# A change to a kernel

A Trainium2 kernel in Tile. Each change is traced through the code before it is run; then its result is given, and at the end why.

## The inputs

From the reference program:

~~~python
D_MODEL = 1024
BATCH = 1
SEQ = 256
DEPTH = 2
GRID_W = 64
CTX_LEN = 256
D_MIX = D_MODEL
MIX_W = D_MIX // 4
EPS = 1e-6
GLA_HEADS = 4
GLA_DK = MIX_W // GLA_HEADS // 2
GLA_DV = MIX_W // GLA_HEADS
GLA_RANK = 16
GLA_GATE_NORM = 16.0
GLA_CHUNK = 16
RET_HEADS = 4
RET_DK = MIX_W // RET_HEADS
RET_DV = MIX_W // RET_HEADS
RET_CHUNK = 64
ROPE_BASE = 10000.0
S5_GROUP_CH = 16
S5_GROUPS = MIX_W // S5_GROUP_CH
S5_STATE = 64
DN_HEADS = 4
DN_DK = MIX_W // DN_HEADS
DN_DV = MIX_W // DN_HEADS
DN_CONV = 5
DN_CHUNK = 64
N_EXPERTS = 16
N_GROUPS = 4
EXPERTS_PER_GROUP = N_EXPERTS // N_GROUPS
TOP_K = 2
D_FF_EXPERT = D_MODEL // 2
N_MOD = 6
D_IN = sum(IN_SIZES)
F32 = jnp.float32
kernel_name = 'hybrid_dit_gla_ret_s5_gdn_moe'
~~~

The reference program's inputs, by name, type and shape:

~~~text
x: float32 [1, 256, 1024]
c: float32 [1, 1024]
ctx: float32 [1, 256, 1024]
c_ctx: float32 [1024]
w_ada: float32 [2, 1024, 6144]
b_ada: float32 [2, 6144]
norm_g: float32 [2, 2, 1024]
w_in: float32 [2, 1024, 3120]
w_out: float32 [2, 1024, 1024]
gla_gk_w: float32 [2, 2, 16, 128]
gla_gk_b: float32 [2, 2, 128]
ret_decay_logit: float32 [2, 2, 4]
s5_lambda_re: float32 [2, 2, 16, 64]
s5_lambda_im: float32 [2, 2, 16, 64]
s5_log_dt: float32 [2, 2, 16]
s5_b_re: float32 [2, 16, 64, 16]
s5_b_im: float32 [2, 16, 64, 16]
s5_c_re: float32 [2, 16, 16, 64]
s5_c_im: float32 [2, 16, 16, 64]
s5_d: float32 [2, 256]
s5_glu_w: float32 [2, 256, 256]
s5_glu_b: float32 [2, 256]
dn_conv_w: float32 [2, 5, 768]
dn_a_log: float32 [2, 2, 4]
dn_dt_bias: float32 [2, 2, 4]
router_w: float32 [1024, 16]
router_b: float32 [16]
moe_w_gate: float32 [2, 16, 1024, 512]
moe_w_up: float32 [2, 16, 1024, 512]
moe_w_down: float32 [2, 16, 512, 1024]
final_norm_g: float32 [1024]
~~~

## The kernel

This version passes the check below. Parts that the changes do not touch are left out, as marked.

~~~python
import numpy as np
import concourse.bass as bass
import concourse.tile as tile
from concourse import mybir
F32 = mybir.dt.float32
F32R = mybir.dt.float32r
BF16 = mybir.dt.bfloat16
I32 = mybir.dt.int32
AF = mybir.ActivationFunctionType
ALU = mybir.AluOpType
AX = mybir.AxisListType
PSUM = bass.MemoryType.PSUM
D = 1024
T = 512
LC = 256
EPS = 1e-6
FLOOR = -43.0
def shape_consts():
    c = {}
    p = np.arange(128)
    u, r = p[:, None], p[None, :]
    c["ident"] = (u == r).astype(np.float32)
# ... lines 23 to 68 left out
EARLY = ("ident", "eps", "ones", "pick")
class Consts:
    def __init__(self, nc, pool, src):
        self.nc, self.src, self.at = nc, src, {}
        blocks = self.blocks()
        widths = [sum(v.shape[1] for n, v in blocks.items() if (n in EARLY) == e) for e in (True, False)]
        self.t = [pool.tile([128, w], F32, name=f"consts{i}") for i, w in enumerate(widths)]
        at = [0, 0]
        for n, v in blocks.items():
            i = int(n not in EARLY)
            self.at[n] = (i, at[i], at[i] + v.shape[1])
            at[i] += v.shape[1]
    @staticmethod
    def blocks():
        b = shape_consts()
        return {n: b[n] for n in sorted(b, key=lambda n: n not in EARLY)}
    def load(self, i):
        a = self.t[0].shape[1]
        self.nc.sync.dma_start(self.t[i], self.src[:, a:] if i else self.src[:, :a])
    def __getitem__(self, k):
        i, a, b = self.at[k]
        return self.t[i][:, a:b]
    @staticmethod
    def array():
        return np.ascontiguousarray(np.concatenate(list(Consts.blocks().values()), axis=1).astype(np.float32))
class K:
    def __init__(self, tc, C, ps, u, sm, ring):
        self.tc, self.nc, self.C, self.ps, self.up, self.sm, self.rp = tc, tc.nc, C, ps, u, sm, ring
        self.eps = C["eps"]
        self.track = "a"
        self.cls, self.at, self.phase = 0, {}, 0
    def bank(self, name, track=None):
        t = track or self.track
        return self.ps.tile([128, 512], F32, name="ps_" + name, tag=t, bufs=BANKS[t])
    def u(self, name, n=1024, track=None):
        t = track or self.track
        return self.up.tile([128, 1024], F32, name=name, tag=t, bufs=TILES[t])[:, :n]
    def order(self, i):
        t = self.tc
        self.at[self.cls] = t.cur_priority
        self.cls = i = i + self.phase
        t.cur_priority = self.at.setdefault(i, 100000 * i)
    def ring(self, name="ring", which=0):
        return self.rp.tile([128, 2048], F32, name=name, tag=f"ring{which}", bufs=RINGS[which])
    def parts(self, src, name, track="w"):
        n = int(np.prod(src.shape[1:]))
        out = []
        for x in ("hi", "lo"):
            t = self.u(f"{name}_{x}", n, track).bitcast(F32R)[:src.shape[0]]
            if len(src.shape) == 3:
                t = t.rearrange("p (a n) -> p a n", a=src.shape[1])
            out.append(t)
        self.nc.scalar.activation(out[0], src, AF.Copy)
        self.nc.vector.tensor_tensor(out[1], src, out[0].bitcast(F32), ALU.subtract)
        return out
    def exp_ln(self):
        self.tc.keep_in_program_order(self.nc.scalar.preload_act_table_set("natural_log_exp_and_others"))
    def s(self, name, shape, bufs=1):
        return self.sm.tile(shape, F32, name=name, tag=name, bufs=bufs)
def sigmoid(nc, t):
    nc.scalar.activation(t, t, AF.Ln, bias=1.0)
    nc.scalar.activation(t, t, AF.Exp, scale=-1.0)
def gla(k, qT, kT, v, zT, gkw, t0):
    nc, C = k.nc, k.C
    nt = 4 - t0
    q0 = t0 * 128
    NQ = nt * 128
    la = k.u("gla_la").rearrange("p (t n) -> p t n", t=4)
    for half in range(2):
        lo = k.bank("gla")
# ... lines 139 to 165 left out
    S = [{}, {}]
# ... lines 167 to 170 left out
            nc.tensor.transpose(p[:, i * 128:(i + 1) * 128], ko[:, d, order[i]], C["ident"])
# ... lines 172 to 183 left out
    A = []
# ... lines 185 to 187 left out
    AD = k.u("gla_AD", 4 * nt * 32).rearrange("p (h t r) -> p h t r", h=4, t=nt)
# ... lines 189 to 220 left out
        xs = [level(lv) if lv > 1 else (qT, kT[:, q0:]) for lv in lvs]
# ... lines 222 to 267 left out
    return oT
def norm_gate(k, oT, gT, center=False):
    nc, C = k.nc, k.C
    n = oT.shape[-1]
# ... lines 272 to 289 left out
def ret(k, qT, kT, v, dlog, t0):
    nc, C = k.nc, k.C
    nt = 4 - t0
    NQ = nt * 128
# ... lines 294 to 319 left out
        pv = p.rearrange("p (a n) -> p a n", a=2)
        xs = x[:, :, o:o + 256]
# ... lines 322 to 327 left out
    for half in range(2):
# ... lines 329 to 333 left out
                nc.tensor.transpose(p[:, o:o + 128], kT[:, hp, tt * 128:(tt + 1) * 128], C["ident"])
        nc.scalar.activation(kr[:, 2 * half:2 * half + 2].rearrange("p t n -> p (t n)"), p, AF.Copy)
    S = [{}, {}]
# ... lines 337 to 357 left out
    A = []
# ... lines 359 to 396 left out
def tri_inverse(nc, N, G, X, P):
    def view(t, row, col, n, nr, ncol, step):
        return bass.AP(tensor=t.tensor, offset=t.offset + col * 32 + row,
                       ap=[list(t.ap[0]), [step, n], [32, ncol], [1, nr]])
    nc.vector.tensor_scalar(view(G, 1, 0, 16, 1, 1, 66), view(N, 1, 0, 16, 1, 1, 66), -1.0, None, op0=ALU.mult)
    for b in (2, 4, 8):
        nb = 16 // b
        step = 2 * b * 33
        C, A = view(N, b, 0, nb, b, b, step), view(G, 0, 0, nb, b, b, step)
        B, O = view(G, b, b, nb, b, b, step), view(G, b, 0, nb, b, b, step)
# ... lines 407 to 416 left out
    def dot(eng, out, left, right, nr, ncol, nk, scratch):
        pv = scratch[:, :ncol * nr * nk].rearrange("p (c r k) -> p c r k", c=ncol, r=nr)
        eng.tensor_tensor(pv, left.rearrange("p k r -> p r k")[:, None].to_broadcast([128, ncol, nr, nk]),
                          right[:, :, None].to_broadcast([128, ncol, nr, nk]), ALU.mult)
        if eng is nc.vector:
            eng.tensor_reduce(out, pv, op=ALU.add, axis=AX.X)
        else:
            while nk > 2:
                nk //= 2
                eng.tensor_tensor(pv[:, :, :, :nk], pv[:, :, :, :nk], pv[:, :, :, nk:2 * nk], ALU.add)
            eng.tensor_tensor(out, pv[:, :, :, 0], pv[:, :, :, 1], ALU.add)
# ... lines 428 to 434 left out
def dn(k, dram, xs, cw, gab, prm, t0):
    nc, C = k.nc, k.C
    nt = 4 - t0
    NQ = nt * 128
# ... lines 439 to 474 left out
    rows = []
    for y in (yk, yv):
        r = k.u("dn_rows")
        for half in range(2):
# ... lines 479 to 483 left out
                    nc.tensor.transpose(p[:, o:o + 128], y[:, hp, tt * 128:(tt + 1) * 128], C["ident"])
# ... lines 485 to 502 left out
    pv = p[:, :64].rearrange("p (a t n) -> p a t n", a=2, t=4)
# ... lines 504 to 511 left out
    be = k.s("dn_be", [128, 4, 8])
# ... lines 513 to 526 left out
        pv = p.rearrange("p (q r) -> p q r", q=16)
        nc.tensor.matmul(pv, C["ident"], C["dn_m" + fb][:, None].to_broadcast([128, 16, 32]), start=True, stop=False)
# ... lines 529 to 562 left out
    k.track = "a"
    N, G = k.u("dn_N"), k.u("dn_G")
# ... lines 565 to 567 left out
    X = k.u("dn_X", 512)
    P = [p[:, i:i + 1024] for p in (k.ring("dn_P", 1), k.ring("dn_P", 1)) for i in (0, 1024)]
# ... lines 570 to 587 left out
    wt, u0, KO = [], [], []
    ke = k.ring("dn_ke", 1)
    KE, KO0 = (ke[:, i:i + 1024].rearrange("p (t h n) -> p t h n", t=4, h=4) for i in (0, 1024))
    for d in range(2):
        f = slice(4 * d, 4 * d + 4)
        VB = vr if d else k.u("dn_VB").rearrange("p (t h n) -> p t h n", t=4, h=4)
        KO.append(kr if d else KO0)
        for out, src, fac, eng in ((KE, kr, eg[:, 0], nc.vector), (VB, vr, be, nc.gpsimd), (KO[d], kr, eg[:, 1], nc.gpsimd)):
# ... lines 596 to 606 left out
        for half in range(2):
# ... lines 608 to 650 left out
    for n in range(16):
        for d in range(2):
# ... lines 653 to 655 left out
            S = sbd[d][n % 2]
# ... lines 657 to 698 left out
    yield oT
def cmul(nc, eng, o, a, b, tmp, neg_im=False):
    eng.tensor_tensor(o[0], a[0], b[0], ALU.mult)
    eng.tensor_tensor(tmp, a[1], b[1], ALU.mult)
    eng.tensor_tensor(o[0], o[0], tmp, ALU.subtract)
    eng.tensor_tensor(o[1], a[0], b[1], ALU.mult)
    eng.tensor_tensor(tmp, a[1], b[0], ALU.mult)
    if neg_im:
        nc.vector.scalar_tensor_tensor(o[1], o[1], -1.0, tmp, op0=ALU.mult, op1=ALU.subtract)
    else:
        eng.tensor_tensor(o[1], o[1], tmp, ALU.add)
def s5_steps(k, lam):
# ... lines 711 to 713 left out
    def w(i):
        return sm[:, i]
    TWO_PI = 6.283185307179586
# ... lines 717 to 754 left out
    for _ in range(3):
# ... lines 756 to 763 left out
def s5(k, dram, dramk, st, get, bc, dskip, gw, gb, t0):
    nc, C = k.nc, k.C
# ... lines 766 to 770 left out
    k.track = "b"
# ... lines 772 to 778 left out
        hi = [pw[:, i, n:n + 1].to_broadcast([128, n, 16]) for i in range(2)]
# ... lines 780 to 783 left out
        pv = pw[:, i].rearrange("p n g -> p g n")
# ... lines 785 to 795 left out
    def spread(eng, name, h, src, a0, pp, neg):
        gs = slice(8 * h, 8 * h + 8)
        o = [k.u(name).rearrange("p (g t c) -> p g t c", g=8, t=8) for _ in range(2)]
        tm = k.u("s5_tm").rearrange("p (g t c) -> p g t c", g=8, t=8)
        cmul(nc, eng, o, [src[:, a0 + i, gs, None].to_broadcast([128, 8, 8, 16]) for i in range(2)],
             [pp[:, i, gs, :, None].to_broadcast([128, 8, 8, 16]) for i in range(2)], tm, neg_im=neg)
        return o
    def matrices(h):
        F = spread(e, "s5_F", h, bbv, 0, pin, False)
        inj = []
        for i in range(2):
            o = k.u("s5_inj")
            for q in range(2):
                p = k.bank("s5_inj")
                for g in range(4):
                    nc.tensor.transpose(p[:, g * 128:(g + 1) * 128], F[i][:, 4 * q + g].rearrange("p t c -> p (t c)"),
                                        C["ident"])
                nc.scalar.activation(o[:, q * 512:(q + 1) * 512], p, AF.Copy)
            inj.append(o.rearrange("p (g n) -> p g n", g=8))
        E = spread(v, "s5_E", h, bcv, 2, pout, True)
        kk = k.u("s5_kk", 480).rearrange("p (s l c) -> p s l c", s=2, l=15)
        pf, pb = ([k.bank("s5_kk")[:, :480].rearrange("p (s l c) -> p s l c", s=2, l=15) for _ in range(2)])
        for s in range(2):
            for q in range(4):
                g = 8 * h + 4 * s + q
                g8 = 4 * s + q
                qs = slice(32 * q, 32 * q + 16)
                for i in range(2):
                    nc.tensor.matmul(pf[qs, s, 8:15], bbv[f, i, g], E[i][f, g8, 0:7], start=i == 0, stop=i == 1)
# ... lines 825 to 828 left out
        for q in range(4):
            qs = slice(32 * q, 32 * q + 16)
            nc.scalar.activation(kk[qs, :, 7:], pf[qs, :, 7:], AF.Copy)
            nc.scalar.activation(kk[qs, :, :7], pb[qs, :, :7], AF.Copy)
            v.tensor_tensor(kk[qs, :, 7], kk[qs, :, 7], dskip[qs, 2 * h:2 * h + 2], ALU.add)
        dv = dramk[h].rearrange("c (s q) n -> q c s n", q=4)
        for q in range(4):
            nc.sync.dma_start(dv[q], kk[32 * q:32 * q + 16].rearrange("p s l c -> p s (l c)"))
        Tm = k.u("s5_T").rearrange("p (g n) -> p g n", g=8)
        for s in range(8):
            nc.sync.dma_start(Tm[16 * s:16 * s + 16], dramk[h][:, :, (7 - s) * 16:(15 - s) * 16])
        return inj, E, Tm
    M0 = matrices(0)
    W = [k.u("s5_W").rearrange("p (g n) -> p g n", g=16) for _ in range(2)]
    R = k.u("s5_R")
# ... lines 844 to 854 left out
    yield
    k.track = "b"
    su = get()
    d0 = dram[0].rearrange("(s c) (h g n) -> h s g c n", s=8, h=2, g=8)
    for h in range(2):
        for s in range(8):
            nc.sync.dma_start(d0[h, s], su[:, h, s])
    u = k.u("s5_u")
    nc.sync.dma_start(u, dram[0])
    u = u.rearrange("p (g n) -> p g n", g=16)
    y = None
    for h in range(2):
        inj, E, Tm = M0 if h == 0 else matrices(1)
        hs = slice(8 * h, 8 * h + 8)
        I = k.u("s5_I").rearrange("p (a g n) -> p a g n", a=2, g=8)
        for i in range(2):
# ... lines 871 to 883 left out
        v.tensor_tensor(I[:, 0], I[:, 0], t[:, 0], ALU.add)
        v.tensor_tensor(I[:, 1], I[:, 1], t[:, 1], ALU.subtract)
        for i in range(2):
            v.tensor_tensor_scan(t[:, i].rearrange("p g n -> p (g n)"), R[:, 512 * h:512 * h + 512],
# ... lines 888 to 891 left out
        e.tensor_tensor(t[:, 1], w[0], t[:, 1], ALU.mult)
        for i, op in ((0, ALU.subtract), (1, ALU.add)):
            v.tensor_tensor(w[i][f, :, 1:], t[f, i, :, :63], I[f, i, :, :63], op)
            x, y1, z1 = (a.rearrange("p g (e n) -> p g e n", e=2) for a in (w[i][b], t[b, i], I[b, i]))
# ... lines 896 to 902 left out
        pv = p[:, :8 * nch].rearrange("p (g n) -> p g n", g=8)
        for g in range(8):
            gg = 8 * h + g
            nc.tensor.matmul(pv[:, g], Tm[:, g], u[:, gg, c0:], start=True, stop=False)
            for i in range(2):
                nc.tensor.matmul(pv[:, g], E[i][:, g].rearrange("p t c -> p (t c)"), W[i][:, gg, c0:], start=False,
                                 stop=i == 1)
        nc.scalar.activation(y[:, hs], pv, AF.Copy)
    z = k.u("s5_z", 16 * nch).rearrange("p (g n) -> p g n", g=16)
    nc.scalar.activation(z, y, AF.Square)
    v.tensor_scalar(z, z, 0.044715, 1.0, op0=ALU.mult, op1=ALU.add)
    v.tensor_tensor(z, z, y, ALU.mult)
    g2 = 2.0 * float(np.sqrt(2.0 / np.pi))
    v.tensor_scalar(z, z, FLOOR / g2, None, op0=ALU.max)
    nc.scalar.activation(z, z, AF.Exp, scale=-g2)
    sigmoid(nc, z)
    e.tensor_tensor(y, y, z, ALU.mult)
    nc.sync.dma_start(dram[1][:, :16 * nch], y)
    yield
    k.track = "b"
    d1 = dram[1][:, :16 * nch].rearrange("(s c) (h g n) -> h s g c n", s=8, h=2, g=8)
    yt = k.u("s5_yt", 16 * nch).rearrange("p (h s n) -> p h s n", h=2, s=8)
    for h in range(2):
        for s in range(8):
            nc.sync.dma_start(yt[:, h, s], d1[h, s])
    gw = gw()
    n = 8 * nch
    out = k.u("s5_out", 2 * n).rearrange("p (a n) -> p a n", a=2)
    for o in range(2):
        p = k.bank("s5_glu")
        for h in range(2):
            nc.tensor.matmul(p[:, :n], gw[:, h, o * 128:(o + 1) * 128], yt[:, h].rearrange("p s n -> p (s n)"),
                             start=h == 0, stop=h == 1)
        x = k.u("s5_e", n)
        v.tensor_scalar(x, p[:, :n], gb[:, o:o + 1], FLOOR, op0=ALU.add, op1=ALU.max)
        nc.scalar.activation(x, x, AF.Exp, scale=-1.0)
        sigmoid(nc, x)
        v.tensor_tensor(out[:, o].rearrange("p (n s) -> p s n", s=8), yt[:, o], x.rearrange("p (s n) -> p s n", s=8),
                        ALU.mult)
    yield out
SECTIONS = dict(gq=(0, 128), gk=(128, 256), gv=(256, 512), gg=(512, 768), gz=(768, 800), rq=(800, 1056), rk=(1056, 1312),
                rv=(1312, 1568), rg=(1568, 1824), su=(1824, 2080), dq=(2080, 2336), dk=(2336, 2592), dv=(2592, 2848),
                dg=(2848, 3104), ab=(3104, 3120))
LOADS = (("dk",), ("dv",), ("dq",), ("gz", "ab"), ("gv",), ("gq", "gk"), ("su",), ("rk",), ("rq",), ("rv",), ("gg",), ("dg",),
         ("rg",))
CAPS = (128, 96)
PARTS = ((6, 6, 0), (6, 2, 0))
VIA = 15
KEPT = ("gz", "gv", "gqk", "rk", "rv", "rq", "gg", "dg", "rg")
def width(load):
    return sum(SECTIONS[n][1] - SECTIONS[n][0] for n in load)
def small_params(a):
    def per_part(x):
        x = np.asarray(x)
        return np.moveaxis(x.reshape(-1, 128), 1, 0)
    def everywhere(x):
        x = np.asarray(x).reshape(1, -1)
        return np.broadcast_to(x, (128, x.size))
    blocks = {}
    if a is None:
        z = np.zeros
        a = dict(b_ada=z((2, 6144)), norm_g=z((2, 2, 1024)), final_norm_g=z(1024), c=z((1, 1024)), c_ctx=z(1024),
                 s5_lambda_re=z((2, 2, 16, 64)), s5_lambda_im=z((2, 2, 16, 64)), s5_log_dt=z((2, 2, 16)),
                 s5_d=z((2, 256)), s5_glu_b=z((2, 256)), ret_decay_logit=z((2, 2, 4)), dn_dt_bias=z((2, 2, 4)),
                 dn_a_log=z((2, 2, 4)), dn_conv_w=z((2, 5, 768)), router_b=z(16), router_w=z((1024, 16)))
    blocks["b_ada"] = per_part(a["b_ada"])
    blocks["norm_g"] = per_part(a["norm_g"])
    blocks["final_g"] = per_part(a["final_norm_g"])
    blocks["c"] = np.concatenate([per_part(a["c"])[:, :, None], per_part(a["c_ctx"])[:, :, None]], 2).reshape(128, 16)
    lam = [np.asarray(a[n]).transpose(1, 3, 0, 2) for n in ("s5_lambda_re", "s5_lambda_im")]
    lam.append(np.repeat(np.asarray(a["s5_log_dt"]).transpose(1, 0, 2)[:, None], 64, 1))
    blocks["lam"] = np.stack(lam, 2).reshape(128, 96)
    for i in range(2):
        d = np.zeros((4, 32, 4, 16), np.float32)
        dd = np.asarray(a["s5_d"])[i].reshape(4, 4, 16)
        for c in range(16):
            d[:, c, :, c] = dd[:, :, c].T
        blocks[f"skip{i}"] = d.reshape(128, 64)
        blocks[f"glu_b{i}"] = per_part(np.asarray(a["s5_glu_b"])[i])
        dl = np.asarray(a["ret_decay_logit"])[i]
        blocks[f"ret{i}"] = np.concatenate(
            [everywhere(dl), np.repeat(dl.reshape(2, 2, 2).transpose(2, 0, 1).reshape(2, 4), 64, 0)], 1)
        blocks[f"dn{i}"] = np.concatenate([everywhere(np.asarray(a["dn_dt_bias"])[i]),
                                           everywhere(np.asarray(a["dn_a_log"])[i])], 1)
        blocks[f"cw{i}"] = np.asarray(a["dn_conv_w"])[i].T.reshape(6, 128, 5).transpose(1, 0, 2).reshape(128, 30)
    blocks["router_b"] = everywhere(a["router_b"])
    w = np.zeros((128, 8, 32), np.float32)
# ... lines 990 to 992 left out
def arrays(a):
# ... lines 994 to 999 left out
    w = a["w_in"].reshape(2, 8, 128, 3120)
    for j, load in enumerate(LOADS):
        cols = np.concatenate([w[..., SECTIONS[n][0]:SECTIONS[n][1]] for n in load], -1)
        out[f"w_in{j}"] = cols.transpose(0, 2, 1, 3).reshape(2, 128, -1)
# ... lines 1004 to 1006 left out
    d = a["moe_w_down"].reshape(32, 4, 128, 2, 512).transpose(0, 3, 2, 1, 4).reshape(32, 2, 128, 2048)
    out["w_moe"] = np.concatenate([g, u, d], 1)
    gk = np.zeros((2, 33, 256), np.float32)
    gk[:, :16, :128] = a["gla_gk_w"][:, 0]
# ... lines 1011 to 1014 left out
    for n in ("s5_b_re", "s5_b_im"):
        bc.append(np.tile(a[n].transpose(0, 2, 1, 3).reshape(2, 64, 256), (1, 2, 1)))
    for n in ("s5_c_re", "s5_c_im"):
        bc.append(np.tile(a[n].transpose(0, 3, 1, 2).reshape(2, 64, 256), (1, 2, 1)))
# ... lines 1019 to 1021 left out
def mods(k, P, sc, w, mod, layer, part):
    nc, C = k.nc, k.C
# ... lines 1024 to 1033 left out
    nc.vector.tensor_tensor(mod[:, 4 * part:4 * part + 4], q[:, :8].rearrange("p (a b) -> p a b", b=2),
                            P["b_ada"][:, o:o + 4][:, :, None].to_broadcast([128, 4, 2]), ALU.add)
def rstd(k, xT, lo, hi):
    nc, C = k.nc, k.C
    n = hi - lo
    p = k.bank("rstd")
    for r in range(4):
        sq = k.u("sq", 2 * n).rearrange("p (a n) -> p a n", a=2)
        nc.scalar.activation(sq, xT.t[r].rearrange("p (a n) -> p a n", a=2)[:, :, lo:hi], AF.Square)
        for e in range(2):
            j = 2 * (r % 2) + e
# ... lines 1045 to 1053 left out
class Rows:
    def __init__(self, k, name, n, track="w", dt=F32):
        self.n, self.per = n, 1024 // n
        self.t = [k.u(name, track=track).bitcast(dt) for _ in range(8 // self.per)]
    def __call__(self, i, a=0, b=None):
        o = (i % self.per) * self.n
        return self.t[i // self.per][:, o + a:o + (self.n if b is None else b)]
def modulate(k, xT, g, mod, shift, lo, parts):
    nc = k.nc
    n = T - lo
    A = k.s("mod_A", [128, 8, 2], bufs=2)
    nc.vector.scalar_tensor_tensor(A, mod[:, 8 * shift + 8:8 * shift + 16], 1.0, g[:, :, None].to_broadcast([128, 8, 2]),
                                   op0=ALU.add, op1=ALU.mult)
    r = rstd(k, xT, lo, T)
    out = [Rows(k, "h_hi", n, dt=F32R), Rows(k, "h_lo", n, dt=F32R)] if parts else Rows(k, "h2", n)
    for i in range(8):
        h = k.u("h", n) if parts else out(i)
        (nc.gpsimd if i % 2 else nc.vector).tensor_tensor(h, xT(i, lo), r, ALU.mult)
        for s in range(2):
            a, b = (0, LC) if s else (LC, T)
            if a >= lo:
                c = slice(a - lo, b - lo)
                if s:
                    nc.vector.tensor_scalar(h[:, c], h[:, c], A[:, i, s:s + 1], mod[:, 8 * shift + i, s:s + 1],
# ... lines 1078 to 1081 left out
        if parts:
            nc.scalar.activation(out[0](i), h, AF.Copy)
            nc.vector.tensor_tensor(out[1](i), h, out[0](i).bitcast(F32), ALU.subtract)
    return out
def product3(nc, p, x, w, i, n, step=512):
    m = p.shape[-1]
    for a, b in ((0, 0), (0, 1), (1, 0)):
        for o in range(0, m, step):
            c = slice(o, min(o + step, m))
            nc.tensor.matmul(p[:, c], x[a], w[b][:, c], start=i + a + b + o == 0, stop=i == n - 1 and a == 1,
                             skip_group_check=True)
def project(k, hT, w, load, t0, take, ready=()):
# ... lines 1094 to 1096 left out
    def parts(src):
        if ready:
            return ready.pop(0)
        k.order(0)
        q = k.parts(src, "wi")
        k.order(2)
        return q
    def done(*a):
        k.order(0)
        take(*a)
        k.order(2)
    if name in ("gv", "rv"):
        ws = []
# ... lines 1110 to 1137 left out
def mixers(k, I, P, S, modulated, load_w, between, layer):
    nc, C = k.nc, k.C
    t0 = 2 * layer
    NQ = T - t0 * 128
# ... lines 1142 to 1153 left out
                nc.tensor.transpose(p[:, t * 16:(t + 1) * 16], z[32:48, t * 128:(t + 1) * 128], C["ident"][32:48, 32:48])
# ... lines 1155 to 1177 left out
    def proj(name, w=None, ready=()):
        j = [name in load for load in LOADS].index(True)
        project(k, hT, load_w(j) if w is None else w, LOADS[j], t0, take, ready)
    def kept(name, n=1024):
        t = k.u("k_" + name, n)
        nc.sync.dma_start(t, keep[name][:, :n])
        return t
    def two(t):
        return t.rearrange("p (a n) -> p a n", a=2)
    def four(t):
        return t.rearrange("p (t n) -> p t n", t=4)
    def s5_in():
        return got["su"].rearrange("p (h s n) -> p h s n", h=2, s=8)
    def glu_w():
        gw = k.u("glu_w", 512)
        nc.sync.dma_start(gw, I["glu_w"][layer])
        return gw.rearrange("p (h n) -> p h n", h=2)
# ... lines 1195 to 1199 left out
    k.track = "b"
# ... lines 1201 to 1221 left out
    k.track = "a"
# ... lines 1223 to 1230 left out
    k.track = "b"
# ... lines 1232 to 1239 left out
    k.order(4)
    k.track = "a"
    o = ret(k, two(kept("rq", 2 * NQ)), two(kept("rk")), four(kept("rv")), P[f"ret{layer}"], t0)
    o_ret = norm_gate(k, o, two(kept("rg", 2 * NQ)), center=True)
    k.order(6)
    return [o_gla, o_ret, o_s5, o_dn]
def out_project(k, ws, mix, xT, mod, t0):
    nc = k.nc
    q0 = t0 * 128
    for m in range(8):
        o = (m % 2) * 128
        q = k.parts(ws[m // 2][:, :, o:o + 128], "wo", "a")
        p = k.bank("out_project", "ap"[m % 2])[:, :T - q0]
        for i in range(8):
# ... lines 1254 to 1259 left out
def route(k, h2, P, nt, cap):
    nc, C = k.nc, k.C
    v = nc.vector
    buf = k.u("rt")
    x, sel, ms, oh1, oh2, rank, t = (buf[:, i * 64:i * 64 + nt * 16].rearrange("p (t e) -> p t e", t=nt)
                                     for i in range(7))
    rsel, cwo, cw = (k.s(n, [128, 4, 16])[:, :nt] for n in ("rt_rsel", "rt_cwo", "rt_cw"))
    nc.gpsimd.memset(ms, -1e30)
    p = k.bank("route")
    pv = p[:, :nt * 16].rearrange("p (t e) -> p t e", t=nt)
    rw = P["router_w"].rearrange("p (i e) -> p i e", i=8)
    q = k.bank("route")[:, :nt * 128]
    for i in range(8):
        j = i % 4
        nc.tensor.matmul(q[32 * j:32 * j + 32], rw[:, i], h2(i), start=i < 4, stop=i >= 4)
    s = k.u("rt_q", nt * 128)
    nc.scalar.activation(s, q, AF.Copy)
    for tt in range(nt):
        nc.tensor.matmul(pv[:, tt], s[:, tt * 128:(tt + 1) * 128], C["pick16"], start=True, stop=True)
    v.tensor_scalar(x, pv, FLOOR, None, op0=ALU.max)
    nc.scalar.activation(x, x, AF.Exp, scale=-1.0)
    v.tensor_scalar(x, x, 1.0, None, op0=ALU.add)
    v.reciprocal(x, x)
    v.tensor_tensor(sel, x, P["router_b"][:, None].to_broadcast([128, nt, 16]), ALU.add)
    pr = buf[:, 512:512 + nt * 24].rearrange("p (t g e) -> p t g e", t=nt, g=4)
    sv = sel.rearrange("p t (g e) -> p t g e", g=4)
    for i, (l, r) in enumerate(((sv[..., 0:2], sv[..., 2:4]), (sv[..., 0::2], sv[..., 1::2]),
                                (sv[..., 0:2], sv[..., 3:1:-1]))):
        v.tensor_tensor(pr[..., 2 * i:2 * i + 2], l, r, ALU.add)
# ... lines 1289 to 1291 left out
    def first_max(o, src, w):
        n = src.shape[-1]
        mb = m[:, :, None].to_broadcast([128, nt, n])
        v.tensor_reduce(m, src, op=ALU.max, axis=AX.X)
        v.tensor_tensor(o, src, mb, ALU.is_equal)
        v.tensor_tensor(o, o, w[:, None].to_broadcast([128, nt, n]), ALU.mult)
        v.tensor_reduce(m, o, op=ALU.max, axis=AX.X)
        v.tensor_tensor(o, o, mb, ALU.is_equal)
    g1 = k.s("rt_g1", [128, 4, 4])[:, :nt]
    first_max(g1, g, C["desc16"][:, 12:])
# ... lines 1302 to 1307 left out
    pv = k.bank("route")[:, :(nt + 1) * 16].rearrange("p (t e) -> p t e", e=16)
    nc.tensor.matmul(pv[:, :nt], C["before"], t, start=True, stop=False, skip_group_check=True)
    for tt in range(1, nt + 1):
        nc.tensor.matmul(pv[:, tt:], C["ones"], t[:, :nt + 1 - tt], start=False, stop=tt == nt, skip_group_check=True)
    v.scalar_tensor_tensor(rsel, t, -1e4, pv[:, :nt], op0=ALU.mult, op1=ALU.add)
    mx = k.s("rt_mx", [128, 1])
    mxi = k.sm.tile([128, 1], I32, name="rt_mxi", tag="rt_mxi", bufs=2)
# ... lines 1315 to 1319 left out
    e = k.s("rt_e", [128, 2, 4])[:, :, :nt]
    for i, oh in enumerate((oh1, oh2)):
        for o, src in ((r, rank), (s, x), (e, C["asc16"][:, None].to_broadcast([128, nt, 16]))):
            v.tensor_tensor(t, oh, src, ALU.mult)
# ... lines 1324 to 1328 left out
    wm = k.s("rt_wm", [128, 2, 4], bufs=2)[:, :, :nt]
    v.tensor_tensor(cw, oh1, s[:, 0, :, None].to_broadcast([128, nt, 16]), ALU.mult)
    v.tensor_tensor(t, oh2, s[:, 1, :, None].to_broadcast([128, nt, 16]), ALU.mult)
    v.tensor_tensor(cw, cw, t, ALU.add)
    v.scalar_tensor_tensor(cwo, rank, float(cap), cw, op0=ALU.is_ge, op1=ALU.mult)
    v.tensor_scalar(ok, r, float(cap), None, op0=ALU.is_lt)
    v.tensor_tensor(wm, s, ok, ALU.mult)
    v.tensor_scalar(r, r, float(cap - 1), None, op0=ALU.min)
    v.scalar_tensor_tensor(r, e, float(cap), r, op0=ALU.mult, op1=ALU.add)
    v.tensor_scalar(r, r, float(VIA * cap - 1), None, op0=ALU.min)
    v.scalar_tensor_tensor(wm, e, float(VIA), wm, op0=ALU.is_lt, op1=ALU.mult)
    slot = k.sm.tile([128, 2, 4], I32, name="rt_slot", tag="rt_slot", bufs=2)
    v.tensor_copy(slot[:, :, :nt], r)
    return rsel, slot, wm, cwo, mxi, cw
def moe(k, I, P, S, h2, xT, mod, load_e, between, layer):
    nc, C = k.nc, k.C
    cap = CAPS[layer]
    nt = 4 - 2 * layer
    q0 = T - nt * 128
    k.track = "b"
    rsel, slot, wm, cwo, mxi, cw = route(k, h2, P, nt, cap)
    hi, lo = [], []
    for t in range(nt):
        a, b = k.u("h2_hi", track="a"), k.u("h2_lo", track="a")
        hi.append(a.bitcast(F32R))
        lo.append(b.bitcast(F32R))
        for half in range(2):
            p = k.bank("moe", "a")
            for i in range(4):
                nc.tensor.transpose(p[:, i * 128:(i + 1) * 128], h2(4 * half + i, t * 128, (t + 1) * 128), C["ident"])
            c = slice(512 * half, 512 * half + 512)
            nc.scalar.activation(hi[t][:, c], p, AF.Copy)
            nc.vector.tensor_tensor(lo[t][:, c], p, a[:, c], ALU.subtract)
    def add(acc, t):
        c = q0 + t * 128
        s = 1 if c < LC else 0
        for half in range(2):
            p = k.bank("moe")
            for i in range(4):
                o = 512 * half + 128 * i
                nc.tensor.transpose(p[:, i * 128:(i + 1) * 128], acc[:, o:o + 128], C["ident"])
            for i in range(4):
                m = 4 * half + i
                x = xT(m, c, c + 128)
                nc.vector.scalar_tensor_tensor(x, p[:, i * 128:(i + 1) * 128], mod[:, 40 + m, s:s + 1], x, op0=ALU.mult,
                                               op1=ALU.add)
    def split_into(hi, lo, src):
        nc.scalar.activation(hi, src, AF.Copy)
        nc.vector.tensor_tensor(lo, src, hi.bitcast(F32), ALU.subtract)
    def split(w):
        qs = [k.parts(w[:, 1024 * i:1024 * i + 1024], "w") for i in range(2)]
        return [[x[:, 512 * i:512 * i + 512] for x in q] for q in qs for i in range(2)]
    def product(p, xs, ws, first, last):
        n = len(ws)
        for i, ((xh, xl), (wh, wl)) in enumerate(zip(xs, ws)):
            nc.tensor.matmul(p, xh, wh, start=first and i == 0, stop=False)
            nc.tensor.matmul(p, xh, wl, start=False, stop=False)
            nc.tensor.matmul(p, xl, wh, start=False, stop=last and i == n - 1)
    def gather(e):
        sel = k.u("sel", nt * 128).bitcast(F32R).rearrange("p (t s) -> p t s", t=nt)[:, :, :cap]
        nc.vector.tensor_tensor(sel, C["iota"][:, None, :cap].to_broadcast([128, nt, cap]),
                                rsel[:, :, e:e + 1].to_broadcast([128, nt, cap]), ALU.is_equal)
        xr = k.u("xr")
        for half in range(2):
            d = slice(512 * half, 512 * half + 512)
            p = k.bank("gather", "a")
            for t in range(nt):
                nc.tensor.matmul(p[:cap], sel[:, t], hi[t][:, d], start=t == 0, stop=False)
                nc.tensor.matmul(p[:cap], sel[:, t], lo[t][:, d], start=False, stop=t == nt - 1)
            if half:
                nc.vector.tensor_copy(xr[:cap, d], p[:cap])
            else:
                nc.scalar.activation(xr[:cap, d], p[:cap], AF.Copy)
        x = [k.u("xe").rearrange("p (i s) -> p i s", i=8)[:, :, :cap] for _ in range(2)]
        for half in range(2):
            p = k.bank("gather", "a")
            pv = p[:, :4 * cap].rearrange("p (i s) -> p i s", i=4)
            for i in range(4):
                o = 512 * half + 128 * i
                nc.tensor.transpose(pv[:, i], xr[:cap, o:o + 128], C["ident"][:cap, :cap])
            i = slice(4 * half, 4 * half + 4)
            nc.scalar.activation(x[0][:, i].bitcast(F32R), pv, AF.Copy)
            nc.vector.tensor_tensor(x[1][:, i].bitcast(F32R), pv, x[0][:, i], ALU.subtract)
        if e >= VIA:
            s = k.u("back", nt * 128).rearrange("p (t s) -> p t s", t=nt)[:, :, :cap]
            nc.vector.tensor_tensor(s, sel, cw[:, :, e:e + 1].to_broadcast([128, nt, cap]), ALU.mult)
            p = k.bank("back", "a")
            for t in range(nt):
                nc.tensor.transpose(p[:cap, t * 128:(t + 1) * 128], s[:, t], C["ident"])
            b = k.u("backT", nt * 256).bitcast(F32R).rearrange("p (a n) -> p a n", a=2)[:cap]
            split_into(b[:, 0], b[:, 1], p[:cap, :nt * 128])
            back.append(b)
        return [(x[0][:, i].bitcast(F32R), x[1][:, i].bitcast(F32R)) for i in range(8)]
    def into(xs, e, j):
        p = k.bank("up", "p")[:cap]
        for half in range(2):
            product(p, xs[4 * half:4 * half + 4], split(weight(e, j + half)), half == 0, half == 1)
        return p
    def weight(e, i):
        return load_e(e, i) if e else first[i]
    first = [load_e(0, i) for i in range(6)]
    Y = S["Y"][layer]
    back, before, ys = [], [], []
    xs = gather(0)
    pg, pu = into(xs, 0, 0), into(xs, 0, 2)
    n = nc.values_load(mxi[:1], min_val=0, max_val=T)
    with k.tc.If(n > cap):
        NT = nt * 128
        acc = [k.u("ov_acc") for _ in range(nt)]
        for a in acc:
            nc.gpsimd.memset(a, 0.0)
        with k.tc.For_i(0, 16, 1) as e:
            def weights(i):
                src = I["w_moe"][bass.ds(e + 16 * layer, 1), i].rearrange("a p n -> p (a n)")
                ws = [k.u("ov_w", track="w") for _ in range(2)]
                for h in range(2):
                    nc.sync.dma_start(ws[h], src[:, 1024 * h:1024 * h + 1024])
                return [w[:, o:o + 512] for w in ws for o in (0, 512)]
            ws = [weights(0) + weights(1), weights(2) + weights(3)]
            act = []
            for f in range(4):
                og, ou = k.bank("moe"), k.bank("moe")
                for w, p in zip(ws, (og, ou)):
                    for i in range(8):
                        nc.tensor.matmul(p[:, :NT], w[i][:, f * 128:f * 128 + 128], h2(i), start=i == 0, stop=i == 7)
                if f % 2 == 0:
                    act.append(k.u("ov_act"))
                a = act[-1][:, (f % 2) * NT:(f % 2 + 1) * NT]
                nc.scalar.activation(a, og[:, :NT], AF.Silu)
                nc.vector.tensor_tensor(a, a, ou[:, :NT], ALU.mult)
            for half in range(2):
                ws = weights(4 + half)
                for t in range(nt):
                    p = k.bank("moe")
                    for f in range(4):
                        o = (f % 2) * NT + t * 128
                        nc.tensor.matmul(p, act[f // 2][:, o:o + 128], ws[f], start=f == 0, stop=f == 3)
                    c = slice(512 * half, 512 * half + 512)
                    nc.vector.scalar_tensor_tensor(acc[t][:, c], p, cwo[:, t, 0:1], acc[t][:, c], op0=ALU.mult,
                                                   op1=ALU.add)
            tmp = k.s("ov_tmp", [128, 4, 16])[:, :nt]
            nc.vector.tensor_copy(tmp[:, :, :15], cwo[:, :, 1:])
            nc.vector.tensor_copy(cwo[:, :, :15], tmp[:, :, :15])
        for t in range(nt):
            add(acc[t], t)
    for e in range(16):
        if e:
            pu = into(xs, e, 2)
        act = k.u("act", 512)
        nc.scalar.activation(act[:cap], pg, AF.Silu)
        if e == 15:
            k.exp_ln()
        nc.vector.tensor_tensor(act[:cap], act[:cap], pu, ALU.mult)
        if e < 15:
            xs = gather(e + 1)
        p = k.bank("actT", "b")
        for f in range(4):
            nc.tensor.transpose(p[:, f * cap:(f + 1) * cap], act[:cap, f * 128:(f + 1) * 128], C["ident"][:cap, :cap])
        aT = k.u("actT").rearrange("p (a n) -> p a n", a=2)[:, :, :4 * cap]
        nc.scalar.activation(aT[:, 0].bitcast(F32R), p[:, :4 * cap], AF.Copy)
        nc.vector.tensor_tensor(aT[:, 1].bitcast(F32R), p[:, :4 * cap], aT[:, 0], ALU.subtract)
        ar = aT.bitcast(F32R)
        acts = [(ar[:, 0, f * cap:(f + 1) * cap], ar[:, 1, f * cap:(f + 1) * cap]) for f in range(4)]
        if e < 15:
            pg = into(xs, e + 1, 0)
        y = k.u("y")
        if e >= VIA:
            ys.append([x.bitcast(F32R)[:cap] for x in (y, k.u("y"))])
        for half in range(2):
            p = k.bank("down", "a")
            product(p[:cap], acts, split(weight(e, 4 + half)), True, True)
            c = slice(512 * half, 512 * half + 512)
            o = y[:cap, c]
            if e >= VIA:
                split_into(ys[-1][0][:, c], ys[-1][1][:, c], p[:cap])
            elif half:
                nc.vector.tensor_copy(o, p[:cap])
            else:
                nc.scalar.activation(o, p[:cap], AF.Copy)
        if e < VIA:
            nc.scalar.dma_start(Y[e * cap:(e + 1) * cap], y[:cap])
        if e == 15:
            k.order(7)
            between(PARTS[layer][2], True)
            k.order(6)
        if e == VIA - 1:
            for t in range(nt):
                ya, yb = k.u("ya", track="a"), k.u("yb", track="a")
                for i, o in ((0, ya), (1, yb)):
                    nc.gpsimd.indirect_dma_start(out=o, out_offset=None, in_=Y[:VIA * cap],
                                                 in_offset=bass.IndirectOffsetOnAxis(ap=slot[:, i, t:t + 1], axis=0))
                nc.scalar.activation(ya, ya, AF.Copy, scale=wm[:, 0, t:t + 1])
                nc.vector.scalar_tensor_tensor(ya, yb, wm[:, 1, t:t + 1], ya, op0=ALU.mult, op1=ALU.add)
                before.append(ya)
    ps = [k.bank("last", "aaaabbpp"[m])[:, :nt * 128] for m in range(8)]
    for m, p in enumerate(ps):
        for i in range(16 - VIA):
            for n, (u, w) in enumerate(((0, 0), (0, 1), (1, 0))):
                nc.tensor.matmul(p, ys[i][u][:, m * 128:(m + 1) * 128], back[i][:, w], start=i == 0 and n == 0, stop=False,
                                 skip_group_check=True)
    for t in range(nt):
        for m, p in enumerate(ps):
            nc.tensor.matmul(p[:, t * 128:(t + 1) * 128], before[t][:, m * 128:(m + 1) * 128], C["ident"], start=False,
                             stop=True, skip_group_check=True)
    for s in (1, 0):
        a, b = (0, LC) if s else (LC, T)
        if a >= q0:
            for m, p in enumerate(ps):
                x = xT(m, a, b)
                nc.vector.scalar_tensor_tensor(x, p[:, a - q0:b - q0], mod[:, 40 + m, s:s + 1], x, op0=ALU.mult,
                                               op1=ALU.add)
def trunk(tc, I, out):
    nc = tc.nc
    from contextlib import ExitStack
    with ExitStack() as st:
        pool = lambda n, b, **kw: st.enter_context(tc.tile_pool(name=n, bufs=b, **kw))
        pp, ring, u, sm = pool("pp", 1), pool("ring", 1), pool("u", 1), pool("sm", 1)
        ps, dr = pool("ps", 1, space=PSUM), pool("dr", 1, space=bass.MemoryType.DRAM)
        nc.scalar.preload_act_table_set("natural_log_exp_and_others")
        shapes = {n: x.shape[1] for n, x in small_params(None).items()}
        P, o = {}, 0
        pt = pp.tile([128, sum(shapes.values())], F32, name="params")
        nc.sync.dma_start(pt, I["params"])
        for n, w in shapes.items():
            P[n] = pt[:, o:o + w]
            o += w
        C = Consts(nc, pp, I["consts"])
        C.load(0)
        k = K(tc, C, ps, u, sm, ring)
        def load(src, n=2048, which=0):
            w = k.ring(which=which)
            nc.sync.dma_start(w[:, :n], src)
            return w
        def rows(src):
            x = Rows(k, "xT", T, "b")
            for i, t in enumerate(x.t):
                nc.sync.dma_start(t, src[:, 1024 * i:1024 * i + 1024])
            return x
        xT = rows(I["xT"])
        mod = [pp.tile([128, 48, 2], F32, name=f"mod{i}") for i in range(2)]
        S = dict(dram=[dr.tile([128, 1024], F32, name=f"scratch{i}") for i in range(4)],
                 dram5=[dr.tile([16, 8, 240], F32, name=f"scratch5{i}") for i in range(2)],
                 xT=dr.tile([128, 4096], F32, name="xT_kept"),
                 keep=[{n: dr.tile([128, 1024], F32, name=f"keep_{n}{i}") for n in KEPT} for i in range(2)],
                 Y=[dr.tile([VIA * CAPS[i], 1024], F32, name=f"Y{i}") for i in range(2)])
        S["s5"] = s5_steps(k, P["lam"].rearrange("p (a g) -> p a g", a=3))
        sc = pp.tile([128, 8, 32], F32, name="sc")
# ... lines 1576 to 1581 left out
        nc.vector.tensor_tensor(sc[:, :, :2], cv.rearrange("p (i s) -> p i s", s=2), cs.rearrange("p (i s) -> p i s", s=2),
                                ALU.mult)
        assert 4 + sum(map(sum, PARTS)) == 24
        todo = [(i, j) for i in range(2) for j in range(12)]
        def condition(first=False, both=False):
            i, j = todo.pop(0)
            src = [I["w_ada"][12 * i + j, h] for h in range(2)]
            if first and j == 3:
                w = [[k.u("w_ada", track="w") for _ in range(2)] for _ in src]
                for ts, x in zip(w, src):
                    for a, t in enumerate(ts):
                        nc.sync.dma_start(t, x[:, 1024 * a:1024 * a + 1024])
                w = [[t[:, o:o + 512] for t in ts for o in (0, 512)] for ts in w]
            else:
                w = [load(x, which=h * (first or both)) for h, x in enumerate(src)]
                w = [[t[:, 512 * i:512 * i + 512] for i in range(4)] for t in w]
            mods(k, P, sc, w, mod[i], i, j)
        for _ in range(4):
            condition(True)
        for layer in range(2):
# ... lines 1602 to 1604 left out
            def load_w(j):
                n = 8 * width(LOADS[j])
                return load(I[f"w_in{j}"][layer], n)[:, :n].rearrange("p (i n) -> p i n", i=8)
            def between(n, both=False):
                for _ in range(n):
                    condition(both=both)
            def modulated():
                k.track = "a"
                return modulate(k, xT, g[:, layer, 0], mod[layer], 0, 0, True)
            if layer:
                for i, t in enumerate(xT.t):
                    nc.sync.dma_start(S["xT"][:, 1024 * i:1024 * i + 1024], t)
            mix = mixers(k, I, P, S, modulated, load_w, between, layer)
            ws = [load(I["w_out"][4 * layer + i], which=i % 2).rearrange("p (i n) -> p i n", i=8) for i in range(4)]
            xT = rows(S["xT"] if layer else I["xT"])
            out_project(k, ws, mix, xT, mod[layer], t0)
            k.order(7)
            between(PARTS[layer][1], True)
            k.order(6)
            k.track = "a"
            h2 = modulate(k, xT, g[:, layer, 1], mod[layer], 3, t0 * 128, False)
            moe(k, I, P, S, h2, xT, mod[layer], lambda e, i: load(I["w_moe"][16 * layer + e, i], which=i % 2),
                between, layer)
        k.track = "b"
        r = rstd(k, xT, LC, T)
        for h in range(2):
# ... lines 1631 to 1635 left out
TILES = dict(a=8, b=12, w=12)
BANKS = dict(a=4, b=2, p=2)
RINGS = (3, 3)
def build(nc, shapes):
    I = {n: nc.dram_tensor("in_" + n, list(s), F32, kind="ExternalInput").ap() for n, s in shapes.items()}
    out = nc.dram_tensor("out", [128, 2048], F32, kind="ExternalOutput").ap()
    with tile.TileContext(nc, schedule_with_timeline_sim=True) as tc:
        trunk(tc, I, out)
def kernel(**inputs):
    import concourse.bacc as bacc
    from concourse.bass_utils import run_bass_kernel_spmd
    arr = arrays(inputs)
    nc = bacc.Bacc("TRN2", target_bir_lowering=False, num_devices=1)
    build(nc, {n: x.shape for n, x in arr.items()})
    r = run_bass_kernel_spmd(nc, [{"in_" + n: x for n, x in arr.items()}], core_ids=[0])
    o = r.results[0]["out"]
    return np.ascontiguousarray(o.reshape(128, 8, 256).transpose(2, 1, 0).reshape(1, 256, 1024))
~~~

## The check

Each version is built for the chip and then run in the instruction-level simulator with its race detector on. The run must end, and the outputs must be finite and agree with the reference within bounds. A version can fail by a data race, a semaphore race, a deadlock, NaN or inf, wrong values, a read of memory that it has not written, or a refusal by the build. The simulator fills memory that was never written with NaN and refuses most reads of bytes that still belong to an earlier tile. Tile gives a tile its slot at its first write; tiles of one tag take their slots in the order in which the code first writes them, while other ready work may be reordered; a deadlock over slots is found when the kernel is built. The race detector takes semaphore waits and drains, with what follows from them, as order. Queue order serves between TensorE's matmuls and transposes, except in the row-tile case below; on another engine it does not order a compute instruction's write after an earlier compute instruction's read, whatever the distance. It also counts as data races, when nothing orders them, two engines on one PSUM bank and 32-partition quadrant, reads included; two matmuls from different row tiles of one tiling mode into one bank and quadrant; and two Pool instructions in which different Q7 cores both read or both write the same 16 partitions, the cores being counted from each operand's start partition. A wait on an engine's compute instruction covers its earlier compute instructions. Most reads of SBUF or PSUM bytes last written under another tensor's name are refused, padding included.

## Change 1, to the kernel above

~~~diff
--- before.py
+++ after.py
@@ -946,8 +946,9 @@
 LOADS = (("dk",), ("dv",), ("dq",), ("gz", "ab"), ("gv",), ("gq", "gk"), ("su",), ("rk",), ("rq",), ("rv",), ("gg",), ("dg",),
          ("rg",))
 CAPS = (128, 96)
-PARTS = ((6, 6, 0), (6, 2, 0))
+PARTS = ((6, 8, 0), (4, 2, 0))
 VIA = 15
+XTAGS = (("w", "b"), ("a", "b"))
 KEPT = ("gz", "gv", "gqk", "rk", "rv", "rq", "gg", "dg", "rg")
 def width(load):
     return sum(SECTIONS[n][1] - SECTIONS[n][0] for n in load)
@@ -1385,40 +1386,37 @@
             nc.tensor.matmul(p, xh, wl, start=False, stop=False)
             nc.tensor.matmul(p, xl, wh, start=False, stop=last and i == n - 1)
     def gather(e):
-        sel = k.u("sel", nt * 128).bitcast(F32R).rearrange("p (t s) -> p t s", t=nt)[:, :, :cap]
-        nc.vector.tensor_tensor(sel, C["iota"][:, None, :cap].to_broadcast([128, nt, cap]),
-                                rsel[:, :, e:e + 1].to_broadcast([128, nt, cap]), ALU.is_equal)
-        xr = k.u("xr")
-        for half in range(2):
-            d = slice(512 * half, 512 * half + 512)
-            p = k.bank("gather", "a")
-            for t in range(nt):
-                nc.tensor.matmul(p[:cap], sel[:, t], hi[t][:, d], start=t == 0, stop=False)
-                nc.tensor.matmul(p[:cap], sel[:, t], lo[t][:, d], start=False, stop=t == nt - 1)
-            if half:
-                nc.vector.tensor_copy(xr[:cap, d], p[:cap])
+        sel = k.u("sel", 2 * nt * cap).bitcast(F32R).rearrange("p (t g s) -> p t g s", t=nt, g=2)
+        nc.vector.tensor_tensor(sel, C["iota"][:, None, None, :cap].to_broadcast([128, nt, 2, cap]),
+                                rsel[:, :, e:e + 2, None].to_broadcast([128, nt, 2, cap]), ALU.is_equal)
+        n = 2 * cap
+        xs = [k.u("xe", 4 * n, track=XTAGS[layer][e // 2 % 2]).bitcast(F32R) for _ in range(4)]
+        out = [[], []]
+        for m in range(8):
+            p = k.bank("gather", "a")[:, :2 * n]
+            for i, rows in enumerate((hi, lo)):
+                for t in range(nt):
+                    nc.tensor.matmul(p[:, i * n:(i + 1) * n], rows[t][:, m * 128:(m + 1) * 128],
+                                     sel[:, t].rearrange("p g s -> p (g s)"), start=t == 0, stop=t == nt - 1)
+            x = xs[m // 2][:, m % 2 * 2 * n:(m % 2 + 1) * 2 * n]
+            if m % 2:
+                nc.scalar.activation(x, p, AF.Copy)
             else:
-                nc.scalar.activation(xr[:cap, d], p[:cap], AF.Copy)
-        x = [k.u("xe").rearrange("p (i s) -> p i s", i=8)[:, :, :cap] for _ in range(2)]
-        for half in range(2):
-            p = k.bank("gather", "a")
-            pv = p[:, :4 * cap].rearrange("p (i s) -> p i s", i=4)
-            for i in range(4):
-                o = 512 * half + 128 * i
-                nc.tensor.transpose(pv[:, i], xr[:cap, o:o + 128], C["ident"][:cap, :cap])
-            i = slice(4 * half, 4 * half + 4)
-            nc.scalar.activation(x[0][:, i].bitcast(F32R), pv, AF.Copy)
-            nc.vector.tensor_tensor(x[1][:, i].bitcast(F32R), pv, x[0][:, i], ALU.subtract)
-        if e >= VIA:
+                nc.vector.tensor_copy(x, p)
+            for g in range(2):
+                out[g].append((x[:, g * cap:(g + 1) * cap], x[:, n + g * cap:n + (g + 1) * cap]))
+        for g in range(2):
+            if e + g < VIA:
+                continue
             s = k.u("back", nt * 128).rearrange("p (t s) -> p t s", t=nt)[:, :, :cap]
-            nc.vector.tensor_tensor(s, sel, cw[:, :, e:e + 1].to_broadcast([128, nt, cap]), ALU.mult)
+            nc.vector.tensor_tensor(s, sel[:, :, g], cw[:, :, e + g:e + g + 1].to_broadcast([128, nt, cap]), ALU.mult)
             p = k.bank("back", "a")
             for t in range(nt):
                 nc.tensor.transpose(p[:cap, t * 128:(t + 1) * 128], s[:, t], C["ident"])
             b = k.u("backT", nt * 256).bitcast(F32R).rearrange("p (a n) -> p a n", a=2)[:cap]
             split_into(b[:, 0], b[:, 1], p[:cap, :nt * 128])
             back.append(b)
-        return [(x[0][:, i].bitcast(F32R), x[1][:, i].bitcast(F32R)) for i in range(8)]
+        return out
     def into(xs, e, j):
         p = k.bank("up", "p")[:cap]
         for half in range(2):
@@ -1426,11 +1424,10 @@
         return p
     def weight(e, i):
         return load_e(e, i) if e else first[i]
-    first = [load_e(0, i) for i in range(6)]
     Y = S["Y"][layer]
     back, before, ys = [], [], []
-    xs = gather(0)
-    pg, pu = into(xs, 0, 0), into(xs, 0, 2)
+    xs, after = gather(0)
+    first = [load_e(0, i) for i in range(6)]
     n = nc.values_load(mxi[:1], min_val=0, max_val=T)
     with k.tc.If(n > cap):
         NT = nt * 128
@@ -1438,26 +1435,29 @@
         for a in acc:
             nc.gpsimd.memset(a, 0.0)
         with k.tc.For_i(0, 16, 1) as e:
-            def weights(i):
-                src = I["w_moe"][bass.ds(e + 16 * layer, 1), i].rearrange("a p n -> p (a n)")
-                ws = [k.u("ov_w", track="w") for _ in range(2)]
-                for h in range(2):
-                    nc.sync.dma_start(ws[h], src[:, 1024 * h:1024 * h + 1024])
-                return [w[:, o:o + 512] for w in ws for o in (0, 512)]
-            ws = [weights(0) + weights(1), weights(2) + weights(3)]
+            def chunk(i):
+                return I["w_moe"][bass.ds(e + 16 * layer, 1), i].rearrange("a p (j n) -> p (a j) n", j=4)
             act = []
             for f in range(4):
-                og, ou = k.bank("moe"), k.bank("moe")
-                for w, p in zip(ws, (og, ou)):
-                    for i in range(8):
-                        nc.tensor.matmul(p[:, :NT], w[i][:, f * 128:f * 128 + 128], h2(i), start=i == 0, stop=i == 7)
+                ps = []
+                for i in (0, 2):
+                    w = k.u("ov_w", track="w").rearrange("p (j n) -> p j n", j=8)
+                    for h in range(2):
+                        nc.sync.dma_start(w[:, 4 * h:4 * h + 4], chunk(i + h)[:, :, f * 128:f * 128 + 128])
+                    ps.append(k.bank("moe")[:, :NT])
+                    for j in range(8):
+                        nc.tensor.matmul(ps[-1], w[:, j], h2(j), start=j == 0, stop=j == 7)
                 if f % 2 == 0:
                     act.append(k.u("ov_act"))
                 a = act[-1][:, (f % 2) * NT:(f % 2 + 1) * NT]
-                nc.scalar.activation(a, og[:, :NT], AF.Silu)
-                nc.vector.tensor_tensor(a, a, ou[:, :NT], ALU.mult)
+                nc.scalar.activation(a, ps[0], AF.Silu)
+                nc.vector.tensor_tensor(a, a, ps[1], ALU.mult)
             for half in range(2):
-                ws = weights(4 + half)
+                ws = []
+                for h in range(2):
+                    w = k.u("ov_w", track="w").rearrange("p (j n) -> p j n", j=2)
+                    nc.sync.dma_start(w, chunk(4 + half)[:, 2 * h:2 * h + 2])
+                    ws += [w[:, 0], w[:, 1]]
                 for t in range(nt):
                     p = k.bank("moe")
                     for f in range(4):
@@ -1471,16 +1471,17 @@
             nc.vector.tensor_copy(cwo[:, :, :15], tmp[:, :, :15])
         for t in range(nt):
             add(acc[t], t)
+    pg = into(xs, 0, 0)
     for e in range(16):
-        if e:
-            pu = into(xs, e, 2)
+        pu = into(xs, e, 2)
         act = k.u("act", 512)
         nc.scalar.activation(act[:cap], pg, AF.Silu)
         if e == 15:
             k.exp_ln()
         nc.vector.tensor_tensor(act[:cap], act[:cap], pu, ALU.mult)
-        if e < 15:
-            xs = gather(e + 1)
+        xs = after
+        if e % 2 and e < 15:
+            xs, after = gather(e + 1)
         p = k.bank("actT", "b")
         for f in range(4):
             nc.tensor.transpose(p[:, f * cap:(f + 1) * cap], act[:cap, f * 128:(f + 1) * 128], C["ident"][:cap, :cap])
~~~

### Trace

1. The hunks in diff order.
 - `PARTS` goes from (6,6,0),(6,2,0) to (6,8,0),(4,2,0). It changes when `condition` fills `mod[1]` through the rings.
 - `XTAGS` picks the tag of the `xe` tiles: w/b in layer 0, a/b in layer 1.
 - `gather(e)` now serves two experts. It uses a wider `sel` (tag b), four `xe` tiles, eight banks in turn of tag a to fill them, and no transposes of the gathered rows. It returns two lists.
 - `first` moves after `gather(0)`, and `pg`, `pu` of expert 0 move after the `If`.
 - The overflow loop loads `ov_w` (tag w) in column slices, two tiles at a time.
 - The main loop hands `xs`/`after` on and gathers only at odd e.

2. `PARTS`: 4 + 14 + 6 = 24, so the assert holds. Layer 0 pops j 0..3, then 4..9, then eight more: 10, 11 and layer 1's 0..5. Layer 1 pops 6..9, then 10, 11. `mods` writes columns 4j..4j+3. Layer 1's first `modulate` needs columns 0..15 (j 0..3), `moe` needs 40..47 (j 10, 11), and the second `modulate` needs 24..39 (j 6..9). All are written earlier in code. The use of `PARTS[layer][0]` stands in lines left out. With a plain count it fits; no guess is made.

3. Shapes in `gather`. Layer 0: nt=4, cap=128, `sel` 2·4·128 = 1024 columns, n=256, tile 4n=1024. Layer 1: nt=2, cap=96, `sel` 384, n=192, tile 768. All fit a 1024-wide tile. The `iota` and `rsel` views broadcast to [128,nt,2,cap], four dims, as `spread` already uses on the same engine. The last `gather` is e=14, so `rsel[:, :, 14:16]` is inside 16.

4. Could the two matmul groups of one bank spoil each other? `p[:, i * n:(i + 1) * n]` spans 512 columns at most, exactly one 2 KiB bank. For i=0, t runs start to stop; then i=1 starts. The Trainium skill's PSUM page says a first matmul clears bits over the bank, not data. The hi group is complete by then in code order, the TensorE matmuls complete in order, and no later matmul adds to it. The disjoint columns keep the hi data. It is the shape of the s5 loop over `pv[:, g]`.

5. Values. Old code summed sel·hi + sel·lo, transposed, and split again. Now the hi half of the bank is one-hot selected hi (or zero), and the other half is lo. Both are already float32r values, so the copy to a float32r view keeps them. With lhsT = `rows[t][:, m*128:(m+1)*128]` (tokens × features) and rhs = `sel` (tokens × slots), out is features × slots, the layout `into` wants. For m=3: tile 1, columns 512..1023 in layer 0; expert g takes x[:, 128g:128g+128] and x[:, 256+128g:...]. m=0, 2, 4, 6 first-write the four tiles, and m odd fills the other half. Every byte read is written. Both copies read PSUM, on ScalarE and VectorE, which may; the outputs are SBUF.

6. `back`: only e=14, g=1 passes `e + g < VIA`. `sel[:, :, 1]` is [128,nt,cap], as is `cw[:, :, 15:16]` broadcast. `back` gets one element, as 16 − VIA expects.

7. Which expert does `into` meet? Before the loop: `pg` is expert 0.
 - e=0: `pu` uses xs=0; `xs = after` is 1; `pg` = into(1).
 - e=1: `pu` uses 1, then `gather(2)` sets 2 and 3; `pg` = into(2).
 - e=2: `pu` uses 2; xs=3.
 - e=13: `gather(14)`. e=14: xs=15, `pg` = into(15). e=15: `pu` uses 15, no gather.
 Each expert matches its weights.

8. Rings. `first` takes ring0 for 0, 2, 4 and ring1 for 1, 3, 5: three each, equal to `RINGS`. They stay across the `If`, which uses `ov_w` and no ring. Afterwards `into(xs,0,0)` frees first[0] and first[1], before expert 1's loads need those slots. No load of a later expert is coded before the reader that frees its slot.

9. Does tag w run out in layer 0? h2 holds 4 (n=512, two per tile), `xe` of gather(0) holds 4, leaving 4 of 12 inside the `If`. The old loop would have wanted eight at once there. The new loop takes two `ov_w` per f, each dead after eight matmuls, then two per half. It fits. After the `If` h2 is dead, so 8 serve `split`, which takes 4 per weight. gather(4) comes at e=3, after into(1,2) ended gather(0)'s tiles; every earlier parts tile has its matmuls earlier in code.

10. Tag b, layer 0. xT holds 4. Inside the `If`: 4 `ov_acc` and 2 `ov_act` make 10. At e=1: xT 4, act, sel, xe 4 make 10, then actT and y make 12, with sel already finished by actT and the old y freed by its DMA. At gather(14), e=13: 4 + act + sel + 4 xe + `back` + `backT` is 12, and sel ends before `backT`. Then 4 + 4 + `backT` leaves 3 for act, actT, y. At e=15 into(15,2) frees `xe` before act is filled. The two b sets never overlap, since gather(12) lies in w or a.

11. Tag a. Layer 0: hi/lo hold 8 of 8, and no `xe` goes there. Layer 1: hi/lo 4 plus xe 4 is 8, exactly full. Who else wants a before these end? `ya`/`yb` at e=14 only. gather(14) then has ended hi/lo, and into(13,2) ended gather(12)'s `xe`. `split` uses w; overflow tiles use b and w. No cycle shows.

12. PSUM tags. The overflow pair takes the two b banks, freed by the activation and the multiply before the next f. `pg`/`pu` no longer sit in p across the `If`; in the loop two p banks alternate as `act` reads them. Eight `gather` banks rotate through four, each freed by its copy. Tile orders engines within a bank by semaphores.

13. `chunk`: `"a p (j n) -> p (a j) n"` groups a size-1 dim as the old `(a n)` did, giving [128,4,512]. Slice f gives [128,4,128] into `w[:, 4*h:4*h+4]`, so block 4h+j meets `h2(4h+j)`, the old list order. Down: `[:, 2*h:2*h+2]` gives ws[2h], ws[2h+1], i.e. ws[f]. Runs of the slice f loads are 512 B, about 512 descriptors per DMA over the engines, far below the limit. The DMA destination steps stay inside a partition. The names `ps` and `w` are rebound before later use.

14. Weighing. The riskiest new access is `xe` in tag a of layer 1 and tag w of layer 0, held across the `If`; steps 9 and 11 close it by counts of 8 of 8 and 4 free for a pair of `ov_w`. Hazards in printed lines all close. What stays open is the left-out use of `PARTS[layer][0]`. The forecast is that the version passes.

Verdict before the run: it passes the check (chance of passing: 86 in 100).

### Result

The version deadlocked.

~~~text
DeadlockException: Deadlock detected!
Tile ov_w_5206 (needed by I-5185, BassTileConditionalBlock from kernel.py::1432) is waiting for a slot of tag 'w' of pool 'u' (bufs=12); only 8 of that tag's slots are held (by h2_4886, h2_4887, h2_4888, h2_4889, xe_5075, xe_5076, xe_5077, xe_5078), but this control-flow block can't start until as many are free as its body uses.
Tile ring_5537 (needed by I-5538, InstDMACopy from kernel.py::1561) is waiting for a slot of tag 'ring0' of pool 'ring' (bufs=3); all of that tag's slots are held by ring_5159, ring_5163, ring_5167.
Tile ring_5559 (needed by I-5560, InstDMACopy from kernel.py::1561) is waiting for a slot of tag 'ring1' of pool 'ring' (bufs=3); all of that tag's slots are held by ring_5161, ring_5165, ring_5169.
If the tiles on a line above must be live at the same time, raise bufs= for their tag or give some of them another tag.
  line 1650, in kernel: build(nc, {n: x.shape for n, x in arr.items()})
  line 1643, in build: with tile.TileContext(nc, schedule_with_timeline_sim=True) as tc:
~~~

## Trying a fix

The first line is the root. At the `If`, tag w holds 8 of 12: four `h2` tiles and four `xe` tiles of `gather(0)`, which layer 0's `XTAGS` puts in w. The block starts only with enough slots free for its body; four are too few. Step 9 counted two live `ov_w` tiles, but the body codes 4·2 + 2·2 = 12, whose loads may run ahead. `into(xs, 0, 0)` was moved after the `If`, and its `split` tiles are tag w too, first written after `ov_w`, so no reader can end the `xe` tiles first. The ring lines follow: `first` fills 3 + 3 slots and its readers wait too. A repair must free w before the block. Layer 0 has no other tag: a is full with `hi`/`lo`, and b would need 4 + 4 + 6 = 14. Gathering after the block supplies it.

~~~diff
--- before.py
+++ after.py
@@ -1427,5 +1427,4 @@
     Y = S["Y"][layer]
     back, before, ys = [], [], []
-    xs, after = gather(0)
     first = [load_e(0, i) for i in range(6)]
     n = nc.values_load(mxi[:1], min_val=0, max_val=T)
@@ -1472,4 +1471,5 @@
         for t in range(nt):
             add(acc[t], t)
+    xs, after = gather(0)
     pg = into(xs, 0, 0)
     for e in range(16):
~~~

Only `h2` then holds w at the block, leaving 8 free as the passing kernel did with as many `ov_w` tiles. The body changes neither `rsel` nor `hi`/`lo`, so `gather(0)` reads the same values afterwards. After the block, `xe` takes four w slots and `split` has the other eight. Layer 1 fills tag a with 4 + 4. The risk is a second slot cycle in tag b around `gather(14)`, where the count reaches 12, or in the overflow body. Chance of passing: 82 in 100.

The patched version passed the check.

The run confirms that w frees enough for the block once `gather(0)` follows it; nothing was run on a chip. It does not show how many slots the body uses. The patch cures the fault for the check and gives up preparing experts 0 and 1 before the overflow block. "A repair must free w before the block" is too strong: a body needing at most four slots would also fit.

## Why change 1 failed

The rule comes from the message: a control-flow block starts only when enough slots of a tag are free for its body. The body's use exceeds 4, and in the patched version 8 free slots suffice; the exact figure is not printed.

Having a reader of expert 0 before the `If` would not have been enough. The four `xe` tiles hold experts 0 and 1 together, so they also wait for `pg = into(xs, e + 1, 0)` and `pu = into(xs, e, 2)`, coded in the loop after the block. The `split` tiles of all these products are tag w too, and are first written after `ov_w`.

Before the change, `xe` was in tag b, one expert at a time, and both products stood before the `If`. Tag w had 8 free slots there as well. That body also made 12 `ov_w` calls while only 8 slots were free, so a block's use is not simply the number of calls.

On a chip. The build stops while the instructions are being ordered, so no program exists and nothing reaches a chip.

The trace in hindsight. Step 9 went wrong: "The new loop takes two `ov_w` per f, each dead after eight matmuls, then two per half. It fits." It counted tiles live in code order and took that for the block's demand. Yet `w = k.u("ov_w", track="w")` is a fresh tile each time, and an `If` is scheduled as one unit, so the demand of its whole body had to be set against the 4 free slots that the step counted correctly.

The trace also noted that `xe` stays held across the `If` and that into(1,2) ends it, without asking whether that reader can run before the block has started.

Step 8 is right that `first` stays across the `If`, but the rings can drain only if the block starts. Step 14 repeats the error with "4 free for a pair of `ov_w`". The patched version keeps the counts of steps 10 and 11 for the later gathers, and the build found no deadlock there.

To carry over. When a change holds tiles across an `If` whose body allocates from the same tag, compare the free slots with what the block as scheduled may use, which with fresh tiles in unrolled loops can exceed the number live in code order. Then check whether the readers that free the held tiles are coded after the block and need that tag themselves.
